# Two attention layers (windowed, then latent) with gated embeddings and RMS norms

A Trainium2 kernel in Tile, and a series of changes to it. Each change is traced through the code, then its result is given.

The kernel keeps 512 tokens in four row tiles and holds transposed activations as F32R high and low parts, so that each projection is a sum of three matmul products. Weights arrive by sync DMA in `load_w`, are split by ScalarE and GpSimd, and take rotating slots in `wp` or in the pool named by `self.wx`. `na_heads` and `mla_heads` compute scores, a softmax with its row maximum, transposed probabilities and the value product per head pair, using four PSUM tags of two banks each. `out_proj` and `gate_phase` add into the residual tiles `res`, and `rms` with `rows_to_cols` prepares the next input. Tile derives every semaphore from the reads and writes, and slot counts per tag limit how far work runs ahead.

## The inputs

The reference program's inputs, by name, type and shape:

~~~text
x: float32 [1, 512, 1024]
p: float32 [2, 1, 512, 256]
norm_g: float32 [2, 1024]
na_w_in: float32 [1, 1024, 4096]
na_rpb: float32 [1, 16, 15, 31]
na_w_out: float32 [1, 1024, 1024]
mla_w_in: float32 [1, 1024, 1696]
mla_q_norm: float32 [1, 384]
mla_w_qb: float32 [1, 384, 1536]
mla_kv_norm: float32 [1, 256]
mla_w_kvb: float32 [1, 256, 2048]
mla_w_out: float32 [1, 1024, 1024]
ple_norm: float32 [2, 1024]
ple_w_gate: float32 [2, 1024, 1024]
ple_w_proj: float32 [2, 256, 1024]
final_norm: float32 [1024]
~~~

## The kernel

This version passes the check below.

~~~python
from contextlib import ExitStack
import concourse.bass as bass
import concourse.tile as tile
from concourse import mybir
F32 = mybir.dt.float32
F32R = mybir.dt.float32r
AF = mybir.ActivationFunctionType
ALU = mybir.AluOpType
AX = mybir.AxisListType
PSUM = bass.MemoryType.PSUM
P = 128
S = 512
D = 1024
NT = S // P
KD = D // P
H = 16
EPS = 1e-6
NEG = -3.0e38
QSC = 96.0 ** -0.5
def win(t, r0, r1, off, dims):
    b = t[r0:r1]
    return bass.AP(tensor=b.tensor, offset=b.offset + off, ap=[list(b.ap[0])] + [list(d) for d in dims])
class Trunk:
    def __init__(self, tc, ctx, a, dbg=None):
        self.tc, self.nc, self.a = tc, tc.nc, a
        self.dbg = dbg or {}
        nc = self.nc
        ec = ctx.enter_context
        self.const = ec(tc.tile_pool(name="const", bufs=1))
        self.big = ec(tc.tile_pool(name="big", bufs=8))
        self.zp = ec(tc.tile_pool(name="zp", bufs=8))
        self.wp = ec(tc.tile_pool(name="wp", bufs=4))
        self.ps = ec(tc.tile_pool(name="ps", bufs=2, space=PSUM))
        self.ident = self.const.tile([P, P], F32, name="ident")
        nc.sync.dma_start(self.ident, a["ident"])
        self.half = self.const.tile([P, 1], F32, name="half")
        nc.vector.memset(self.half, -0.5)
        self.small = ec(tc.tile_pool(name="small", bufs=8))
        self.wx, self.wn, self.wxn = None, 0, 0
    def bigtile(self, name):
        return self.big.tile([P, 4, S], F32R, name=name, tag="big")
    def psum(self, tag, shape=(P, S)):
        t = self.ps.tile([P, S], F32, name="ps_" + tag, tag=tag)
        return t
    def load_w(self, ap, n, extra=False):
        nc = self.nc
        if extra:
            extra = self.wn % (3 + self.wxn) >= 3
            self.wn += 1
        pool = self.wx if extra else self.wp
        raw = self.wp.tile([P, 1024], F32, name="wraw", tag="wraw", bufs=3)
        nc.sync.dma_start(raw[:, :n], ap)
        hi = pool.tile([P, 1024], F32R, name="whi", tag="whi", bufs=self.wxn if extra else 3)
        lo = pool.tile([P, 1024], F32R, name="wlo", tag="wlo", bufs=self.wxn if extra else 3)
        nc.scalar.activation(hi[:, :n], raw[:, :n], AF.Copy)
        nc.gpsimd.tensor_tensor(out=lo[:, :n], in0=raw[:, :n], in1=hi[:, :n].bitcast(F32), op=ALU.subtract)
        return hi, lo
    def split(self, hi, lo, src, scale=1.0):
        nc = self.nc
        nc.scalar.activation(hi, src, AF.Copy, scale=scale)
        if scale == 1.0:
            nc.vector.tensor_tensor(out=lo, in0=src, in1=hi.bitcast(F32), op=ALU.subtract)
        else:
            nc.vector.scalar_tensor_tensor(lo, src, scale, hi.bitcast(F32), op0=ALU.mult, op1=ALU.subtract)
    def move(self, dst, src):
        self.nc.sync.dma_start(dst.bitcast(F32), src.bitcast(F32))
    def mms(self, out, terms):
        nc = self.nc
        n = len(terms)
        for i, (l, r) in enumerate(terms):
            nc.tensor.matmul(out, l, r, start=i == 0, stop=i == n - 1)
    def rms(self, dst, src, g, n):
        nc = self.nc
        ss = self.small.tile([P, 1], F32, name="ss", tag="ss")
        rs = self.small.tile([P, 1], F32, name="rs", tag="rs")
        nc.scalar.activation(dst, src, AF.Square, accum_out=ss)
        nc.vector.tensor_scalar(ss, ss, 1.0 / n, EPS, op0=ALU.mult, op1=ALU.add)
        nc.gpsimd.tensor_tensor(out=rs, in0=ss, in1=self.half, op=ALU.pow)
        nc.vector.scalar_tensor_tensor(dst, src, rs, g, op0=ALU.mult, op1=ALU.mult)
    def bcast(self, pool, ap, n, name, tag=None, bufs=None):
        t = pool.tile([P, n], F32, name=name, tag=tag or name, bufs=bufs or 1)
        self.nc.sync.dma_start(t, bass.AP(tensor=ap.tensor, offset=ap.offset, ap=[[0, P], [1, n]]))
        return t
    def transposes(self, blocks):
        t = self.psum("T")
        for i, b in enumerate(blocks):
            self.nc.tensor.transpose(t[:, i * P:(i + 1) * P], b, self.ident)
        return t
    def rows_to_cols(self, xn, dst):
        for g in range(2):
            t = self.transposes([xn[:, (4 * g + i) * P:(4 * g + i + 1) * P] for i in range(4)])
            hi, lo = dst(g)
            self.split(hi, lo, t.rearrange("p (a b) -> p a b", a=4))
    def proj_T(self, out, w, xT):
        whi, wlo = w
        xh, xl = xT
        t = []
        W = lambda a, k: a[:, k * P:(k + 1) * P]
        X = lambda a, k: a[k // 4][:, k % 4, :]
        t += [(W(whi, k), X(xh, k)) for k in range(KD)]
        t += [(W(whi, k), X(xl, k)) for k in range(KD)]
        t += [(W(wlo, k), X(xh, k)) for k in range(KD)]
        self.mms(out, t)
    def z_phase(self, wap, xT):
        zs = []
        for j in range(8):
            w = self.load_w(wap[j], 1024)
            ps = self.psum("mm")
            self.proj_T(ps, w, xT)
            z = self.zp.tile([P, S], F32, name="z", tag="z")
            self.nc.scalar.activation(z, ps, AF.Silu)
            zs.append(z)
        return zs
    def finish_pair(self, pool, OA, OB, z, oT, j):
        nc = self.nc
        tmp = pool.tile([P, S], F32, name="tmp", tag="tmp", bufs=1)
        u = pool.tile([P, S], F32, name="u", tag="u", bufs=2)
        nc.scalar.activation(tmp[0:64], OA[64:128], AF.Copy)
        nc.vector.tensor_tensor(out=u[0:64], in0=OA[0:64], in1=tmp[0:64], op=ALU.add)
        nc.scalar.activation(tmp[64:128], OB[0:64], AF.Copy)
        nc.vector.tensor_tensor(out=u[64:128], in0=OB[64:128], in1=tmp[64:128], op=ALU.add)
        nc.gpsimd.tensor_tensor(out=u, in0=u, in1=z, op=ALU.mult)
        hi = oT[0][j // 4][:, j % 4, :]
        lo = oT[1][j // 4][:, j % 4, :]
        nc.scalar.activation(hi, u, AF.Copy)
        nc.gpsimd.tensor_tensor(out=lo, in0=u, in1=hi.bitcast(F32), op=ALU.subtract)
    def v_split(self, vt, ps):
        src = ps.rearrange("p (g e c) -> p g e c", g=2, e=2)
        hi = win(vt, 0, P, 0, [[256, 2], [192, 2], [1, 64]])
        lo = win(vt, 0, P, 64, [[256, 2], [64, 2], [1, 64]])
        self.split(hi, lo, src)
    def na_heads(self, pool, xT, zs, oT):
        nc, a = self.nc, self.a
        xh, xl = xT
        X = lambda t, k, kt: t[k // 4][:, k % 4, kt * P:(kt + 1) * P]
        for j in range(8):
            if j % 2 == 0:
                g = j // 2
                wv = [self.load_w(a["na_v"][g, c], 1024) for c in range(2)]
                vts = []
                for kt in range(4):
                    ps = self.psum("mm")
                    W = lambda s, k: wv[k // 4][s][:, (k % 4) * 256:(k % 4 + 1) * 256]
                    t = [(X(xh, k, kt), W(0, k)) for k in range(KD)]
                    t += [(X(xl, k, kt), W(0, k)) for k in range(KD)]
                    t += [(X(xh, k, kt), W(1, k)) for k in range(KD)]
                    self.mms(ps[:, :256], t)
                    vt = pool.tile([P, S], F32R, name="vt", tag="vt", bufs=8)
                    self.v_split(vt, ps[:, :256])
                    vts.append(vt)
            wq = self.load_w(a["na_qk"][j], 1024)
            psq = self.psum("mm")
            self.proj_T(psq, wq, xT)
            sa = pool.tile([P, S], F32R, name="sa", tag="qs", bufs=4)
            sb = pool.tile([P, S], F32R, name="sb", tag="qs", bufs=4)
            nc.scalar.activation(sa[0:64], psq[0:64], AF.Copy, scale=0.125)
            nc.scalar.activation(sb[64:128], psq[64:128], AF.Copy, scale=0.125)
            nc.vector.scalar_tensor_tensor(sa[64:128], psq[0:64], 0.125, sa[0:64].bitcast(F32),
                                           op0=ALU.mult, op1=ALU.subtract)
            nc.vector.scalar_tensor_tensor(sb[0:64], psq[64:128], 0.125, sb[64:128].bitcast(F32),
                                           op0=ALU.mult, op1=ALU.subtract)
            s0 = []
            for s in (sa, sb):
                e0 = pool.tile([P, P], F32R, name="s0", tag="s0", bufs=4)
                nc.vector.tensor_copy(e0.rearrange("p (a b) -> p a b", a=2),
                                      win(s, 0, P, 0, [[448, 2], [1, 64]]).bitcast(F32))
                s0.append(e0)
            wk = self.load_w(a["na_qk"][8 + j], 1024)
            psk = self.psum("mm")
            self.proj_T(psk, wk, xT)
            da = pool.tile([P, S], F32R, name="da", tag="kd", bufs=4)
            db = pool.tile([P, S], F32R, name="db", tag="kd", bufs=4)
            kl = pool.tile([P, S], F32R, name="kl", tag="kl", bufs=2)
            nc.scalar.activation(da[0:64], psk[0:64], AF.Copy)
            nc.scalar.activation(da[64:128], psk[0:64], AF.Copy)
            nc.scalar.activation(db[64:128], psk[64:128], AF.Copy)
            nc.scalar.activation(db[0:64], psk[64:128], AF.Copy)
            nc.vector.tensor_tensor(out=kl[0:64], in0=psk[0:64], in1=da[0:64].bitcast(F32), op=ALU.subtract)
            nc.vector.tensor_tensor(out=kl[64:128], in0=psk[64:128], in1=db[64:128].bitcast(F32), op=ALU.subtract)
            O = []
            for e in range(2):
                O.append(self.na_head(pool, 2 * j + e, (sa, sb)[e], s0[e], (da, db)[e], kl, 64 * e,
                                      [vt[:, ((2 * j + e) % 4) * P:((2 * j + e) % 4 + 1) * P] for vt in vts]))
            self.finish_pair(pool, O[0], O[1], zs[j], oT, j)
    def na_head(self, pool, h, sq, s0, dk, kl, r0, vh):
        nc = self.nc
        bias = pool.tile([P, 384], F32, name="bias", tag="bias", bufs=3)
        nc.sync.dma_start(bias, self.a["na_bias"][h])
        ex = pool.tile([P, 896], F32, name="ex", tag="ex", bufs=2)
        mx = self.small.tile([P, 4], F32, name="mx", tag="mx")
        sm = self.small.tile([P, 4], F32, name="sm", tag="sm")
        rc = self.small.tile([P, 4], F32, name="rc", tag="rc")
        ecol = lambda qt: slice(0, 128) if qt == 0 else slice(256 * qt - 128, 256 * qt + 128)
        for half in range(2):
            sp = self.psum("S")
            for i in range(2):
                qt = 2 * half + i
                o = sp[:, i * 256:(i + 1) * 256]
                if qt == 0:
                    o = o.rearrange("p (a b) -> p a b", a=2)
                    lq = s0
                    K = lambda t, a, b: win(t, a, b, 0, [[384, 2], [1, P]])
                else:
                    lq = sq[:, qt * P - 64:qt * P + 64]
                    K = lambda t, a, b: t[a:b, (qt - 1) * P:(qt + 1) * P]
                nc.tensor.matmul(o, lq, K(dk, 0, P), start=True, stop=False)
                nc.tensor.matmul(o, lq[r0:r0 + 64], K(kl, r0, r0 + 64), start=False, stop=True)
            for i in range(2):
                qt = 2 * half + i
                c = slice(qt, qt + 1)
                if qt == 0:
                    for r, sc in ((slice(0, 64), slice(0, 128)), (slice(64, 128), slice(128, 256))):
                        nc.vector.tensor_tensor_reduce(out=ex[r, 0:P], in0=sp[r, sc], in1=bias[r, 0:P], scale=1.0,
                                                       scalar=NEG, op0=ALU.add, op1=ALU.max, accum_out=mx[r, c])
                else:
                    nc.vector.tensor_tensor_reduce(out=ex[:, ecol(qt)], in0=sp[:, i * 256:(i + 1) * 256],
                                                   in1=bias[:, P:], scale=1.0, scalar=NEG, op0=ALU.add, op1=ALU.max,
                                                   accum_out=mx[:, c])
            hs = slice(2 * half, 2 * half + 2)
            nc.vector.tensor_scalar(mx[:, hs], mx[:, hs], -1.0, None, op0=ALU.mult)
            for i in range(2):
                qt = 2 * half + i
                e = ex[:, ecol(qt)]
                nc.scalar.activation(e, e, AF.Exp, bias=mx[:, qt:qt + 1], accum_out=sm[:, qt:qt + 1])
            nc.vector.reciprocal(rc[:, hs], sm[:, hs])
            for i in range(2):
                qt = 2 * half + i
                e = ex[:, ecol(qt)]
                nc.gpsimd.tensor_tensor(out=e, in0=e, in1=rc[:, qt:qt + 1].to_broadcast([P, e.shape[1]]), op=ALU.mult)
        pts = []
        E = lambda qt, s: ex[:, 256 * qt - 128 + s * P:256 * qt + s * P]
        for blocks in ([(0, ex[0:64, 0:P]), (64, E(1, 0)), (192, E(1, 1)), (320, E(2, 0))],
                       [(0, E(2, 1)), (128, E(3, 0)), (256, E(3, 1)), (384, ex[64:128, 0:P])]):
            t = self.psum("T")
            for c, b in blocks:
                r = b.shape[0]
                i = self.ident[64:128, 64:128] if c == 384 else self.ident[0:r, 0:r]
                nc.tensor.transpose(t[:, c:c + r], b, i)
            ph = pool.tile([P, S], F32R, name="ph", tag="pt", bufs=8)
            pl = pool.tile([P, S], F32R, name="pl", tag="pt", bufs=8)
            self.split(ph[:, :448], pl[:, :448], t[:, :448])
            pts.append((ph, pl))
        O = self.psum("O")
        n = 0
        for kt, o, g, c in ((0, 0, 0, 0), (2, 192, 1, 0), (1, 64, 0, 192), (3, 320, 1, 256)):
            w = 192 if kt in (0, 3) else 256
            for s in pts[g]:
                nc.tensor.matmul(O[:, o:o + w], vh[kt], s[:, c:c + w], start=n == 0, stop=n == 7,
                                 skip_group_check=True)
                n += 1
        return O
    def out_proj(self, wap, oT, res, after):
        nc = self.nc
        for n in range(2):
            ws = [self.load_w(wap[n, c], 1024, extra=True) for c in range(4)]
            for t in range(NT):
                ps = self.psum("mm")
                L = lambda s, k: oT[s][k // 4][:, k % 4, t * P:(t + 1) * P]
                W = lambda s, k: ws[k // 2][s][:, (k % 2) * S:(k % 2 + 1) * S]
                m = [(L(0, k), W(0, k)) for k in range(KD)]
                m += [(L(1, k), W(0, k)) for k in range(KD)]
                m += [(L(0, k), W(1, k)) for k in range(KD)]
                self.mms(ps, m)
                r = res[t][:, n * S:(n + 1) * S]
                nc.vector.tensor_tensor(out=r, in0=ps, in1=r, op=ALU.add)
                if n == 1:
                    after(t)
    def gate_phase(self, pool, layer, hnT, res, after):
        nc, a = self.nc, self.a
        praw = self.wp.tile([P, 1024], F32, name="praw", tag="wraw", bufs=3)
        nc.sync.dma_start(praw, a["pT"][layer])
        ph = pool.tile([P, 1024], F32R, name="p_hi", tag="p_hi", bufs=1)
        pl = pool.tile([P, 1024], F32R, name="p_lo", tag="p_lo", bufs=1)
        nc.scalar.activation(ph, praw, AF.Copy)
        nc.gpsimd.tensor_tensor(out=pl, in0=praw, in1=ph.bitcast(F32), op=ALU.subtract)
        for n in range(2):
            ws = [self.load_w(a["gate"][layer, n, c], 1024, extra=True) for c in range(4)]
            wj = self.load_w(a["proj"][layer, n], 1024, extra=True)
            for t in range(NT):
                ps = self.psum("mm")
                L = lambda s, k: hnT[t][:, s * KD + k, :]
                W = lambda s, k: ws[k // 2][s][:, (k % 2) * S:(k % 2 + 1) * S]
                m = [(L(0, k), W(0, k)) for k in range(KD)]
                m += [(L(1, k), W(0, k)) for k in range(KD)]
                m += [(L(0, k), W(1, k)) for k in range(KD)]
                self.mms(ps, m)
                sg = pool.tile([P, S], F32, name="sg", tag="sg", bufs=3)
                nc.scalar.activation(sg, ps, AF.Sigmoid)
                pp = self.psum("S")
                pT = (ph, pl)
                L2 = lambda s, k: pT[s][:, k * S + t * P:k * S + (t + 1) * P]
                W2 = lambda s, k: wj[s][:, k * S:(k + 1) * S]
                m = [(L2(0, k), W2(0, k)) for k in range(2)]
                m += [(L2(1, k), W2(0, k)) for k in range(2)]
                m += [(L2(0, k), W2(1, k)) for k in range(2)]
                self.mms(pp, m)
                nc.vector.tensor_tensor(out=sg, in0=pp, in1=sg, op=ALU.mult)
                r = res[t][:, n * S:(n + 1) * S]
                nc.vector.tensor_tensor(out=r, in0=r, in1=sg, op=ALU.add)
                if n == 1:
                    after(t)
    def mla_c(self, pool, xT, cT, sets):
        nc, a = self.nc, self.a
        tok = pool.tile([P, NT, 2, 16], F32, name="tok", tag="tok", bufs=1)
        nc.sync.dma_start(tok, a["rope_tok"])
        gq = self.bcast(pool, a["q_norm"], 384, "gq")
        gkv = self.bcast(pool, a["kv_norm"], 256, "gkv")
        cs = [pool.tile([P, 672], F32, name=f"c{t}", tag="c", bufs=4) for t in range(NT)]
        xh, xl = xT
        L = lambda s, k, t: s[k // 4][:, k % 4, t * P:(t + 1) * P]
        for part, (w0, wn) in enumerate(((0, 384), (384, 288))):
            ws = [self.load_w(a["mla_c"][part][c], 2 * wn, extra=True) for c in range(4)]
            for t in range(NT):
                ps = self.psum("mm")
                W = lambda s, k: ws[k // 2][s][:, (k % 2) * wn:(k % 2 + 1) * wn]
                m = [(L(xh, k, t), W(0, k)) for k in range(KD)]
                m += [(L(xl, k, t), W(0, k)) for k in range(KD)]
                m += [(L(xh, k, t), W(1, k)) for k in range(KD)]
                self.mms(ps[:, :wn], m)
                nc.scalar.activation(cs[t][:, w0:w0 + wn], ps[:, :wn], AF.Copy)
        slab_h = pool.tile([P, S], F32R, name="slab_h", tag="slab", bufs=2)
        slab_l = pool.tile([P, S], F32R, name="slab_l", tag="slab", bufs=2)
        for t in range(NT):
            c = cs[t]
            cn = pool.tile([P, 768], F32, name="cn", tag="cn", bufs=1)
            self.rms(cn[:, 0:384], c[:, 0:384], gq, 384)
            self.rms(cn[:, 384:640], c[:, 384:640], gkv, 256)
            cos, sin = tok[:, t, 0, :], tok[:, t, 1, :]
            x1, x2 = c[:, 640:656], c[:, 656:672]
            tp = pool.tile([P, 64], F32, name="tp", tag="tp", bufs=2)
            nc.vector.memset(cn[:, 640:672], 0.0)
            nc.vector.memset(cn[:, 736:768], 0.0)
            nc.vector.tensor_tensor(out=tp[:, 0:16], in0=x1, in1=cos, op=ALU.mult)
            nc.vector.tensor_tensor(out=tp[:, 16:32], in0=x2, in1=sin, op=ALU.mult)
            nc.vector.tensor_tensor(out=tp[:, 32:48], in0=x1, in1=sin, op=ALU.mult)
            nc.vector.tensor_tensor(out=tp[:, 48:64], in0=x2, in1=cos, op=ALU.mult)
            for b in (672, 704):
                nc.vector.tensor_tensor(out=cn[:, b:b + 16], in0=tp[:, 0:16], in1=tp[:, 16:32], op=ALU.subtract)
                nc.vector.tensor_tensor(out=cn[:, b + 16:b + 32], in0=tp[:, 32:48], in1=tp[:, 48:64], op=ALU.add)
            t1 = self.transposes([cn[:, i * P:(i + 1) * P] for i in range(4)])
            self.split(cT[0][:, 0:4, t * P:(t + 1) * P], cT[1][:, 0:4, t * P:(t + 1) * P],
                       t1.rearrange("p (a b) -> p a b", a=4))
            t2 = self.transposes([cn[:, i * P:(i + 1) * P] for i in range(4, 6)])
            self.split(cT[0][:, 4, t * P:(t + 1) * P], cT[1][:, 4, t * P:(t + 1) * P], t2[:, 0:P])
            self.split(slab_h[:, t * P:(t + 1) * P], slab_l[:, t * P:(t + 1) * P], t2[:, P:2 * P])
        for st in sets:
            for s, sl in enumerate((slab_h, slab_l)):
                self.move(st["ke"][s][64:96], sl[64:96])
                self.move(st["ko"][s][0:64], sl[0:64])
                self.move(st["qo"][s][0:32], sl[0:32])
    def mla_heads(self, pool, cT, sets, zs, oT):
        nc, a = self.nc, self.a
        rc_t = pool.tile([P, S], F32, name="rope_c", tag="rope_c", bufs=1)
        rs_t = pool.tile([P, S], F32, name="rope_s", tag="rope_s", bufs=1)
        nc.sync.dma_start(rc_t, a["rope_c"])
        nc.sync.dma_start(rs_t, a["rope_s"])
        swap = [(i + 16) % 32 for i in range(32)]
        ch, cl = cT
        def qproj(out, w, o):
            W = lambda s, k: w[s][:, o + k * P:o + (k + 1) * P]
            self.mms(out, [(W(0, k), ch[:, k, :]) for k in range(3)] + [(W(0, k), cl[:, k, :]) for k in range(3)]
                     + [(W(1, k), ch[:, k, :]) for k in range(3)])
        def kproj(out, w, o):
            W = lambda s, k: w[s][:, o + k * P:o + (k + 1) * P]
            self.mms(out, [(W(0, k), ch[:, 3 + k, :]) for k in range(2)]
                     + [(W(0, k), cl[:, 3 + k, :]) for k in range(2)]
                     + [(W(1, k), ch[:, 3 + k, :]) for k in range(2)])
        for g in range(4):
            wr = self.load_w(a["mla_qr"][g], 384)
            psr = self.psum("mm")
            qproj(psr, wr, 0)
            xr = pool.tile([P, S], F32, name="xr", tag="ex", bufs=4)
            sw = pool.tile([P, S], F32, name="sw", tag="ex", bufs=4)
            nc.scalar.activation(xr, psr, AF.Copy)
            nc.vector.stream_shuffle(sw, xr, swap)
            nc.vector.tensor_tensor(out=xr, in0=psr, in1=rc_t, op=ALU.mult)
            nc.gpsimd.tensor_tensor(out=sw, in0=sw, in1=rs_t, op=ALU.mult)
            nc.gpsimd.tensor_tensor(out=xr, in0=xr, in1=sw, op=ALU.add)
            rh = pool.tile([P, S], F32R, name="rh", tag="rh", bufs=1)
            rl = pool.tile([P, S], F32R, name="rl", tag="rl", bufs=1)
            nc.scalar.activation(rh, xr, AF.Copy)
            nc.gpsimd.tensor_tensor(out=rl, in0=xr, in1=rh.bitcast(F32), op=ALU.subtract)
            wkv = self.load_w(a["mla_kv"][g], 1024)
            vts = []
            for t in range(NT):
                ps = self.psum("mm")
                L = lambda s, k: cT[s][:, 3 + k, t * P:(t + 1) * P]
                W = lambda s, k: wkv[s][:, 512 + k * 256:512 + (k + 1) * 256]
                self.mms(ps[:, :256], [(L(0, k), W(0, k)) for k in range(2)] + [(L(1, k), W(0, k)) for k in range(2)]
                         + [(L(0, k), W(1, k)) for k in range(2)])
                vt = pool.tile([P, S], F32R, name="vt", tag="vt", bufs=8)
                self.v_split(vt, ps[:, :256])
                vts.append(vt)
            wn = self.load_w(a["mla_qn"][g], 768)
            for jj in range(2):
                j = 2 * g + jj
                st = sets[j % 2]
                qe, qo, ke, ko = st["qe"], st["qo"], st["ke"], st["ko"]
                psq = self.psum("mm")
                qproj(psq, wn, jj * 384)
                for dst, r in ((qe, slice(0, 64)), (qo, slice(64, 128))):
                    self.split(dst[0][r], dst[1][r], psq[r], QSC)
                for s, rr in enumerate((rh, rl)):
                    self.move(qe[s][64:96], rr[64 * jj:64 * jj + 32])
                    self.move(qo[s][32:64], rr[64 * jj + 32:64 * jj + 64])
                psk = self.psum("mm")
                kproj(psk, wkv, jj * 256)
                for dst, r in ((ke, slice(0, 64)), (ko, slice(64, 128))):
                    self.split(dst[0][r], dst[1][r], psk[r])
                O = []
                for e in range(2):
                    hh = 2 * jj + e
                    O.append(self.mla_head(pool, (qe, qo)[e], (ke, ko)[e], (96, 128)[e],
                                           [vt[:, hh * P:(hh + 1) * P] for vt in vts]))
                self.finish_pair(pool, O[0], O[1], zs[j], oT, j)
    def mla_head(self, pool, q, k, kk, vh):
        nc = self.nc
        mx = self.small.tile([P, 4], F32, name="mx", tag="mx")
        sm = self.small.tile([P, 4], F32, name="sm", tag="sm")
        rc = self.small.tile([P, 4], F32, name="rc", tag="rc")
        ph, pl = self.bigtile("pt_hi"), self.bigtile("pt_lo")
        for qt in range(NT):
            sp = self.psum("S")
            Q = lambda s: q[s][0:kk, qt * P:(qt + 1) * P]
            K = lambda s: k[s][0:kk, :]
            self.mms(sp, [(Q(0), K(0)), (Q(0), K(1)), (Q(1), K(0))])
            c = slice(qt, qt + 1)
            nc.vector.reduce_max(mx[:, c], sp, axis=AX.X, negate=True)
            ex = pool.tile([P, S], F32, name="ex", tag="ex", bufs=4)
            nc.scalar.activation(ex, sp, AF.Exp, bias=mx[:, c], accum_out=sm[:, c])
            nc.vector.reciprocal(rc[:, c], sm[:, c])
            nc.gpsimd.tensor_tensor(out=ex, in0=ex, in1=rc[:, c].to_broadcast([P, S]), op=ALU.mult)
            t = self.transposes([ex[:, i * P:(i + 1) * P] for i in range(4)])
            self.split(ph[:, :, qt * P:(qt + 1) * P], pl[:, :, qt * P:(qt + 1) * P],
                       t.rearrange("p (a b) -> p a b", a=4))
        O = self.psum("O")
        self.mms(O, [(vh[kt], ph[:, kt, :]) for kt in range(4)] + [(vh[kt], pl[:, kt, :]) for kt in range(4)])
        return O
    def run(self):
        tc, nc, a = self.tc, self.nc, self.a
        xT = ([self.bigtile(f"xh{g}") for g in range(2)], [self.bigtile(f"xl{g}") for g in range(2)])
        def colsT(xT, t):
            return lambda g: (xT[0][g][:, :, t * P:(t + 1) * P], xT[1][g][:, :, t * P:(t + 1) * P])
        with tc.tile_pool(name="pre", bufs=4, reuse_waits="tile") as pool:
            xt = []
            for t in range(NT):
                x = pool.tile([P, D], F32, name="x", tag="x")
                nc.sync.dma_start(x, a["x"][t])
                xt.append(x)
                if t == 0:
                    g0 = self.bcast(pool, a["norm_g"][0], D, "g0")
            for t in range(NT):
                xn = pool.tile([P, D], F32, name="xn", tag="xn", bufs=2)
                self.rms(xn, xt[t], g0, D)
                self.rows_to_cols(xn, colsT(xT, t))
        zs = self.z_phase(a["na_z"], xT)
        oT = ([self.bigtile(f"oh{g}") for g in range(2)], [self.bigtile(f"ol{g}") for g in range(2)])
        with tc.tile_pool(name="na", bufs=2, reuse_waits="tile") as pool:
            self.na_heads(pool, xT, zs, oT)
        x1T = None
        with tc.tile_pool(name="dram", bufs=4, space=bass.MemoryType.DRAM) as dram:
            spill = [dram.tile([P, D], F32, name=f"spill{t}") for t in range(NT)]
            for layer in range(2):
                with tc.tile_pool(name=f"out{layer}", bufs=4, reuse_waits="tile") as pool:
                    self.wx, self.wn, self.wxn = pool, 0, 4
                    res = []
                    for t in range(NT):
                        r = pool.tile([P, D], F32, name="r", tag="r")
                        nc.sync.dma_start(r, a["x"][t] if layer == 0 else spill[t])
                        res.append(r)
                    gp = self.bcast(pool, a["ple_norm"][layer], D, "gp")
                    gn = self.bcast(pool, a["norm_g"][1] if layer == 0 else a["final_norm"], D, "gn")
                    hnT = {}
                    def norm_h(t):
                        hn = pool.tile([P, D], F32, name="hn", tag="xn", bufs=2)
                        self.rms(hn, res[t], gp, D)
                        hnT[t] = self.big.tile([P, 2 * KD, P], F32R, name="hnT", tag="big")
                        self.rows_to_cols(hn, lambda g: (hnT[t][:, 4 * g:4 * g + 4, :],
                                                         hnT[t][:, KD + 4 * g:KD + 4 * g + 4, :]))
                    self.out_proj(a["na_o"] if layer == 0 else a["mla_o"], oT, res, norm_h)
                    if layer == 0:
                        x1T = ([self.bigtile(f"x1h{g}") for g in range(2)], [self.bigtile(f"x1l{g}") for g in range(2)])
                        def done(t):
                            nc.sync.dma_start(spill[t], res[t])
                            xn = pool.tile([P, D], F32, name="x1n", tag="xn", bufs=2)
                            self.rms(xn, res[t], gn, D)
                            self.rows_to_cols(xn, colsT(x1T, t))
                    else:
                        def done(t):
                            y = pool.tile([P, D], F32, name="y", tag="xn", bufs=2)
                            self.rms(y, res[t], gn, D)
                            nc.sync.dma_start(a["out"][t], y)
                    self.gate_phase(pool, layer, hnT, res, done)
                if layer == 1:
                    break
                with tc.tile_pool(name="mla", bufs=2, reuse_waits="tile") as pool:
                    cT = [pool.tile([P, 5, S], F32R, name=f"cT{s}", tag="cT", bufs=2) for s in range(2)]
                    sets = []
                    for i in range(2):
                        sets.append({n: [pool.tile([P, S], F32R, name=f"{n}{i}{s}", tag="qk", bufs=16)
                                         for s in range(2)] for n in ("qe", "qo", "ke", "ko")})
                    with tc.tile_pool(name="mlac", bufs=2, reuse_waits="tile") as cpool:
                        self.wx, self.wn, self.wxn = cpool, 0, 2
                        self.mla_c(cpool, x1T, cT, sets)
                    zs = self.z_phase(a["mla_z"], x1T)
                    oT = ([self.bigtile(f"o1h{g}") for g in range(2)], [self.bigtile(f"o1l{g}") for g in range(2)])
                    with tc.tile_pool(name="mlah", bufs=2, reuse_waits="tile") as hpool:
                        self.mla_heads(hpool, cT, sets, zs, oT)
def trunk_kernel(tc, a):
    with ExitStack() as ctx:
        Trunk(tc, ctx, a).run()
def layouts(i):
    import numpy as np
    c = np.ascontiguousarray
    f = {}
    ord_ = np.arange(S).reshape(8, 64).T.reshape(S)
    f["x"] = c(i["x"][0][ord_].reshape(NT, P, D))
    f["pT"] = c(i["p"][:, 0][:, ord_].transpose(0, 2, 1).reshape(2, 2, P, S).transpose(0, 2, 1, 3).reshape(2, P, 1024))
    for n in ("norm_g", "ple_norm", "final_norm"):
        f[n] = c(i[n])
    f["q_norm"], f["kv_norm"] = c(i["mla_q_norm"][0]), c(i["mla_kv_norm"][0])
    def tiles(w, n):
        k, m = w.shape
        return w.reshape(k // P, P, m // n, n).transpose(2, 1, 0, 3)
    w = i["na_w_in"][0]
    f["na_qk"] = c(tiles(w[:, :2048], P).reshape(16, P, 1024))
    f["na_z"] = c(tiles(w[:, 3072:], P).reshape(8, P, 1024))
    f["na_v"] = c(tiles(w[:, 2048:3072], 256).reshape(4, P, 2, 1024).transpose(0, 2, 1, 3))
    def rows(w):
        return c(tiles(w, S).reshape(2, P, 4, 1024).transpose(0, 2, 1, 3))
    f["na_o"] = rows(i["na_w_out"][0])
    f["mla_o"] = rows(i["mla_w_out"][0])
    f["gate"] = c(np.stack([rows(i["ple_w_gate"][l]) for l in range(2)]))
    f["proj"] = c(np.stack([tiles(i["ple_w_proj"][l], S).reshape(2, P, 1024) for l in range(2)]))
    w = i["mla_w_in"][0]
    f["mla_c0"] = c(tiles(w[:, :384], 384).reshape(P, 4, 768).transpose(1, 0, 2))
    f["mla_c1"] = c(tiles(w[:, 384:672], 288).reshape(P, 4, 576).transpose(1, 0, 2))
    f["mla_z"] = c(tiles(w[:, 672:], P).reshape(8, P, 1024))
    w = i["mla_w_qb"][0].reshape(384, H, 96)
    nope = c(w[:, :, :64]).reshape(384, 1024)
    rope = c(w[:, :, 64:]).reshape(384, 512)
    f["mla_qn"] = c(tiles(nope, P).reshape(4, 2, P, 384).transpose(0, 2, 1, 3).reshape(4, P, 768))
    f["mla_qr"] = c(tiles(rope, P).reshape(4, P, 384))
    w = i["mla_w_kvb"][0].reshape(256, H, 128)
    kn = tiles(c(w[:, :, :64]).reshape(256, 1024), P).reshape(4, 2, P, 256).transpose(0, 2, 1, 3).reshape(4, P, 512)
    vv = tiles(c(w[:, :, 64:]).reshape(256, 1024), 256).reshape(4, P, 512)
    f["mla_kv"] = c(np.concatenate([kn, vv], axis=2))
    rpb = i["na_rpb"][0]
    qi = np.arange(P)[:, None]
    bias = np.full((H, P, 384), NEG, np.float32)
    def put(o, q, k):
        qr, qc, kr, kc = q % 8, q // 8, k % 8, k // 8
        st = np.clip(qc - 8, 0, 48)
        ok = (kc >= st) & (kc < st + 16)
        a0, a1 = np.broadcast_arrays(kr - qr + 7, kc - qc + 15)
        qq, ss = np.nonzero(ok)
        bias[:, qq, o + ss] = rpb[:, a0[qq, ss], a1[qq, ss]]
    put(0, np.where(qi < 64, qi, qi + 384), np.where(qi < 64, 0, 384) + np.arange(P)[None])
    put(128, qi + 64, np.arange(256)[None])
    f["na_bias"] = bias
    f["ident"] = np.eye(P, dtype=np.float32)
    inv = (1.0 / (np.float32(10000.0) ** (np.arange(0, 32, 2, dtype=np.float32) / np.float32(32)))).astype(np.float32)
    ang = (ord_.astype(np.float32)[:, None] * inv[None, :]).astype(np.float32).astype(np.float64)
    cos, sin = np.cos(ang).astype(np.float32), np.sin(ang).astype(np.float32)
    f["rope_tok"] = c(np.stack([cos, sin], 1).reshape(NT, P, 2, 16).transpose(1, 0, 2, 3))
    f["rope_c"] = c(np.tile(np.concatenate([cos.T, cos.T]), (4, 1)) * np.float32(QSC))
    f["rope_s"] = c(np.tile(np.concatenate([-sin.T, sin.T]), (4, 1)) * np.float32(QSC))
    return f, ord_
def kernel(**inputs):
    import numpy as np
    import concourse.bacc as bacc
    from concourse.bass_utils import run_bass_kernel_spmd
    arrays, ord_ = layouts({k: np.asarray(v) for k, v in inputs.items()})
    nc = bacc.Bacc("TRN2", target_bir_lowering=False, num_devices=1)
    a = {n: nc.dram_tensor(n, v.shape, mybir.dt.from_np(v.dtype), kind="ExternalInput").ap()
         for n, v in arrays.items()}
    a["out"] = nc.dram_tensor("out", (NT, P, D), F32, kind="ExternalOutput").ap()
    a["mla_c"] = [a["mla_c0"], a["mla_c1"]]
    with tile.TileContext(nc) as tc:
        trunk_kernel(tc, a)
    r = run_bass_kernel_spmd(nc, [arrays], core_ids=[0])
    out = np.empty((1, S, D), np.float32)
    out[0, ord_] = r.results[0]["out"].reshape(S, D)
    return out
~~~

## The check

Each version is built for the chip and then run in the instruction-level simulator with its race detector on. The run must end, and the outputs must be finite and agree with the reference within bounds. A version can fail by a data race (a PSUM bank conflict among them), a semaphore race, a deadlock, NaN or inf, wrong values, a read of memory that it has not written, or a refusal by the build. The simulator fills memory that was never written with NaN and refuses most reads of bytes that still belong to an earlier tile. Tile gives a tile its slot at its first write; tiles of one tag take their slots in the order in which the code first writes them, while other ready work may be reordered; a deadlock over slots is found when the kernel is built.

## Change 1, to the kernel above

~~~diff
--- before.py
+++ after.py
@@ -241,12 +241,13 @@
             self.split(ph[:, :448], pl[:, :448], t[:, :448])
             pts.append((ph, pl))
         O = self.psum("O")
+        nc.vector.memset(O[:, 448:512], 0.0)
         n = 0
         for kt, o, g, c in ((0, 0, 0, 0), (2, 192, 1, 0), (1, 64, 0, 192), (3, 320, 1, 256)):
             w = 192 if kt in (0, 3) else 256
             for s in pts[g]:
-                nc.tensor.matmul(O[:, o:o + w], vh[kt], s[:, c:c + w], start=n == 0, stop=n == 7,
-                                 skip_group_check=True)
+                nc.tensor.matmul(O[:, o:o + w], vh[kt], s[:, c:c + w], start=(kt in (0, 2) and s is pts[g][0]),
+                                 stop=n == 7, skip_group_check=True)
                 n += 1
         return O
     def out_proj(self, wap, oT, res, after):
@@ -322,7 +323,7 @@
         slab_l = pool.tile([P, S], F32R, name="slab_l", tag="slab", bufs=2)
         for t in range(NT):
             c = cs[t]
-            cn = pool.tile([P, 768], F32, name="cn", tag="cn", bufs=1)
+            cn = pool.tile([P, 768], F32, name="cn", tag="cn", bufs=2)
             self.rms(cn[:, 0:384], c[:, 0:384], gq, 384)
             self.rms(cn[:, 384:640], c[:, 384:640], gkv, 256)
             cos, sin = tok[:, t, 0, :], tok[:, t, 1, :]
~~~

The change zeroes columns 448:512 of `O`, sets `start` on the first matmul of `kt` 0 and of `kt` 2 in `na_head`, and gives `cn` two buffers. Two things are to be checked: whether every column of `O` holds the sum of all products due to it once the eight matmuls have run, and whether the second `cn` slot fits in SBUF beside the pools then open.

`O` is [128, 512] fp32, one whole 2 KiB bank. Its matmuls are written in the order `kt` 0 on columns 0:192, `kt` 2 on 192:448, `kt` 1 on 64:320, `kt` 3 on 320:512. The Trainium skill's page "PSUM — Partial Sum Buffer" states that a first matmul clears the written bits of the whole bank on its quadrants. The start on `kt` 2 clears columns 0:192 too, so `kt` 1 overwrites 64:192 and the products of `kt` 0 there are lost. That fault lies in values and shows only when the kernel runs.

The build meets the pools first. `mlac` holds `tok` 512 B, `gq` 1536, `gkv` 1024, four `c` 10752, two `whi` and two `wlo` 16384, two slabs 4096, two `tp` 512, and `cn` now 2 × 3072: 40960 B, or 40 KiB.

Open beside it are `big` 64, `zp` 16, `wp` 36 and `mla` 52 KiB, which is 168 of the 208 KiB usable per partition. `ident` alone takes 512 B of the other 40, and `small` takes more, so `mlac` cannot be placed.

Verdict: the build refuses it.

Result: the version was refused by the build.

~~~text
ValueError: Not enough space for pool "mlac" with 40 kb per partition, max_allocated=0 in MemoryType.SB. There was 38.0625 kb per partition left
  Pool allocated at kernel.py:503
  line 581, in kernel: trunk_kernel(tc, a)
  line 511, in trunk_kernel: with ExitStack() as ctx:
~~~

## Change 2, to the kernel above

~~~diff
--- before.py
+++ after.py
@@ -36,7 +36,7 @@
         self.half = self.const.tile([P, 1], F32, name="half")
         nc.vector.memset(self.half, -0.5)
         self.small = ec(tc.tile_pool(name="small", bufs=8))
-        self.wx, self.wn, self.wxn = None, 0, 0
+        self.wx, self.wn = None, 0
     def bigtile(self, name):
         return self.big.tile([P, 4, S], F32R, name=name, tag="big")
     def psum(self, tag, shape=(P, S)):
@@ -45,13 +45,13 @@
     def load_w(self, ap, n, extra=False):
         nc = self.nc
         if extra:
-            extra = self.wn % (3 + self.wxn) >= 3
+            extra = self.wn % 7 >= 3
             self.wn += 1
         pool = self.wx if extra else self.wp
         raw = self.wp.tile([P, 1024], F32, name="wraw", tag="wraw", bufs=3)
         nc.sync.dma_start(raw[:, :n], ap)
-        hi = pool.tile([P, 1024], F32R, name="whi", tag="whi", bufs=self.wxn if extra else 3)
-        lo = pool.tile([P, 1024], F32R, name="wlo", tag="wlo", bufs=self.wxn if extra else 3)
+        hi = pool.tile([P, 1024], F32R, name="whi", tag="whi", bufs=4 if extra else 3)
+        lo = pool.tile([P, 1024], F32R, name="wlo", tag="wlo", bufs=4 if extra else 3)
         nc.scalar.activation(hi[:, :n], raw[:, :n], AF.Copy)
         nc.gpsimd.tensor_tensor(out=lo[:, :n], in0=raw[:, :n], in1=hi[:, :n].bitcast(F32), op=ALU.subtract)
         return hi, lo
@@ -241,12 +241,13 @@
             self.split(ph[:, :448], pl[:, :448], t[:, :448])
             pts.append((ph, pl))
         O = self.psum("O")
+        nc.vector.memset(O[:, 448:512], 0.0)
         n = 0
         for kt, o, g, c in ((0, 0, 0, 0), (2, 192, 1, 0), (1, 64, 0, 192), (3, 320, 1, 256)):
             w = 192 if kt in (0, 3) else 256
             for s in pts[g]:
-                nc.tensor.matmul(O[:, o:o + w], vh[kt], s[:, c:c + w], start=n == 0, stop=n == 7,
-                                 skip_group_check=True)
+                nc.tensor.matmul(O[:, o:o + w], vh[kt], s[:, c:c + w], start=(kt in (0, 2) and s is pts[g][0]),
+                                 stop=n == 7, skip_group_check=True)
                 n += 1
         return O
     def out_proj(self, wap, oT, res, after):
@@ -309,7 +310,7 @@
         xh, xl = xT
         L = lambda s, k, t: s[k // 4][:, k % 4, t * P:(t + 1) * P]
         for part, (w0, wn) in enumerate(((0, 384), (384, 288))):
-            ws = [self.load_w(a["mla_c"][part][c], 2 * wn, extra=True) for c in range(4)]
+            ws = [self.load_w(a["mla_c"][part][c], 2 * wn) for c in range(4)]
             for t in range(NT):
                 ps = self.psum("mm")
                 W = lambda s, k: ws[k // 2][s][:, (k % 2) * wn:(k % 2 + 1) * wn]
@@ -322,7 +323,7 @@
         slab_l = pool.tile([P, S], F32R, name="slab_l", tag="slab", bufs=2)
         for t in range(NT):
             c = cs[t]
-            cn = pool.tile([P, 768], F32, name="cn", tag="cn", bufs=1)
+            cn = pool.tile([P, 768], F32, name="cn", tag="cn", bufs=2)
             self.rms(cn[:, 0:384], c[:, 0:384], gq, 384)
             self.rms(cn[:, 384:640], c[:, 384:640], gkv, 256)
             cos, sin = tok[:, t, 0, :], tok[:, t, 1, :]
~~~

The change fixes `load_w`'s cycle at seven and its extra slots at four, loads `mla_c` weights without `extra`, zeroes a strip of `O`, changes its `start` flags, and doubles `cn`. Two things are to be checked: whether the `whi` and `wlo` slots suffice for the weights `mla_c` holds together, and whether partial sums in `O` survive each matmul issued with `start` set.

In `mla_c`, `ws` now takes four `whi` and four `wlo` tiles from `wp`, where `extra` is False and each tag has three slots. Every `t` reads all of `ws`, so `ws[0]` to `ws[2]` stay held until the matmuls of `t` = 3 have run.

The fourth `hi` gets its slot when `nc.scalar.activation(hi[:, :n], raw[:, :n], AF.Copy)` writes it, and all three are taken. The group of `t` = 0 can run `W(0, k)` for `k` 0 to 5, but `k` = 6 reads `ws[3][0]`. The group of `t` = 1 can take the second `mm` slot and stops at the same term. Neither reaches its evacuation, so `t` = 2 has no `mm` slot and `t` = 3 never starts. No `whi` slot is freed, and the circle is closed.

The `O` flags are a second fault: the start on `kt` 2 clears the whole bank's bits, and `kt` 1 overwrites the `kt` 0 products in columns 64:192. Only values show that, while the slots are settled at build. `mlac` itself is 24 KiB and fits.

Verdict: it deadlocks.

Result: the version deadlocked.

~~~text
DeadlockException: Deadlock detected!
Tile whi_3509 (needed by I-3511, InstActivation from kernel.py::55) is waiting for a slot of tag 'whi' (without tag= or offset=, a tile's tag is its name) of pool 'wp' (bufs=3); all of that tag's slots are held by whi_3491, whi_3497, whi_3503.
Tile wraw_3629 (needed by I-3630, InstDMACopy from kernel.py::52) is waiting for a slot of tag 'wraw' (without tag= or offset=, a tile's tag is its name) of pool 'wp' (bufs=3); all of that tag's slots are held by wraw_3507, wraw_3617, wraw_3623.
Tile ps_mm_3565 (needed by I-3566, InstMatmult from kernel.py::71) is waiting for a slot of tag 'mm' of pool 'ps' (bufs=2); all of that tag's slots are held by ps_mm_3513, ps_mm_3539.
If the tiles on a line above must be live at the same time, raise bufs= for their tag or give some of them another tag.
[cut]
~~~

## Change 3, to the kernel above

~~~diff
--- before.py
+++ after.py
@@ -505,7 +505,7 @@
                     zs = self.z_phase(a["mla_z"], x1T)
                     oT = ([self.bigtile(f"o1h{g}") for g in range(2)], [self.bigtile(f"o1l{g}") for g in range(2)])
                     with tc.tile_pool(name="mlah", bufs=2, reuse_waits="tile") as hpool:
-                        self.mla_heads(hpool, cT, sets, zs, oT)
+                        last = self.mla_heads(hpool, cT, sets, zs, oT)
 def trunk_kernel(tc, a):
     with ExitStack() as ctx:
         Trunk(tc, ctx, a).run()
@@ -576,7 +576,7 @@
          for n, v in arrays.items()}
     a["out"] = nc.dram_tensor("out", (NT, P, D), F32, kind="ExternalOutput").ap()
     a["mla_c"] = [a["mla_c0"], a["mla_c1"]]
-    with tile.TileContext(nc) as tc:
+    with tile.TileContext(nc, schedule_with_timeline_sim=True) as tc:
         trunk_kernel(tc, a)
     r = run_bass_kernel_spmd(nc, [arrays], core_ids=[0])
     out = np.empty((1, S, D), np.float32)
~~~

The change stores the return value of `mla_heads` in `last` and builds the `TileContext` with `schedule_with_timeline_sim=True`. Two things are to be checked: whether the order chosen under that option still lets every tile obtain its slot and keeps every dependency, and whether nothing in `run` or after it depends on the value of `last`.

The slot counts are fixed by `bufs`, and the new keyword alters none. Taken in code order, `big` with 8 slots holds `xT` and `oT` (4 + 4), then `oT` and `hnT`, then `hnT` and `x1T`, whose first writes in `done` follow the last read of `oT` in `out_proj`. In `mla_heads` at most four outputs and two probability tiles are live at once in that order. `z` uses 8 of 8, `qk` 16 of 16, `O` 2 of 2. `out_proj`, `gate_phase` and `mla_c` keep at most three weights in `wp`, with the rest in `self.wx`. In code order no other tag has more tiles live at once than slots.

A tile waiting for a slot therefore waits only for instructions earlier in the code, and data dependencies point the same way. Tiles of one tag are first written in code order, so reordering ready work closes no circle. The waits come from the tracked reads and writes, whichever order is chosen.

`mla_heads` ends without a return statement, so `last` is None. The assignment is the only line that names `last`; layer 1 then runs `out_proj` and `gate_phase` and leaves at `break`. `trunk_kernel` discards what `run` returns.

Verdict: it passes the check.

Result: the version passed the check.

## Change 4, to the kernel above

~~~diff
--- before.py
+++ after.py
@@ -322,7 +322,7 @@
         slab_l = pool.tile([P, S], F32R, name="slab_l", tag="slab", bufs=2)
         for t in range(NT):
             c = cs[t]
-            cn = pool.tile([P, 768], F32, name="cn", tag="cn", bufs=1)
+            cn = pool.tile([P, 768], F32, name="cn", tag="cn", bufs=2)
             self.rms(cn[:, 0:384], c[:, 0:384], gq, 384)
             self.rms(cn[:, 384:640], c[:, 384:640], gkv, 256)
             cos, sin = tok[:, t, 0, :], tok[:, t, 1, :]
~~~

The change gives the tile `cn` in `mla_c` two buffers in place of one. Two things are to be checked: whether the larger `mlac` pool fits in SBUF beside the other pools open at that point, and whether every column of `cn` that `transposes` reads is written in the same iteration, whichever slot the tile takes.

Per partition, `mlac` holds `tok` 512 B, `gq` 1536, `gkv` 1024, four `c` of 2688, two `whi` and two `wlo` of 4096, two slabs of 2048, two `tp` of 256 and the `cn` slots of 3072. With one `cn` this is 37888 B, 37 KiB; with two it is 40960 B, 40 KiB. The Trainium skill's page "SBUF — State Buffer" gives about 208 KiB usable on trn2. When `mlac` is opened, `big` holds 8 × 8 KiB, `zp` 8 × 2, `wp` 9 × 4, and `mla` two `cT` of 10 plus sixteen `qk` of 2, together 168 KiB. `ident` takes 0.5 KiB of the remaining 40 and `small` takes more, so less than 39.5 KiB is left and 40 KiB does not fit.

The columns are in order. The two `rms` calls write 0:384 and 384:640, the memsets write 640:672 and 736:768, and the loop `for b in (672, 704):` writes 672:736. All six blocks that `transposes` reads are written in the same iteration, in whichever slot. The kernel breaks on space alone.

Verdict: the build refuses it.

Result: the version was refused by the build.

~~~text
ValueError: Not enough space for pool "mlac" with 40 kb per partition, max_allocated=0 in MemoryType.SB. There was 38.0625 kb per partition left
  Pool allocated at kernel.py:502
  line 580, in kernel: trunk_kernel(tc, a)
  line 510, in trunk_kernel: with ExitStack() as ctx:
~~~

## Change 5, to the kernel above

~~~diff
--- before.py
+++ after.py
@@ -345,9 +345,9 @@
             self.split(slab_h[:, t * P:(t + 1) * P], slab_l[:, t * P:(t + 1) * P], t2[:, P:2 * P])
         for st in sets:
             for s, sl in enumerate((slab_h, slab_l)):
-                self.move(st["ke"][s][64:96], sl[64:96])
-                self.move(st["ko"][s][0:64], sl[0:64])
-                self.move(st["qo"][s][0:32], sl[0:32])
+                nc.sync.dma_start(st["ke"][s][64:96], sl[64:96])
+                nc.sync.dma_start(st["ko"][s][0:64], sl[0:64])
+                nc.sync.dma_start(st["qo"][s][0:32], sl[0:32])
     def mla_heads(self, pool, cT, sets, zs, oT):
         nc, a = self.nc, self.a
         rc_t = pool.tile([P, S], F32, name="rope_c", tag="rope_c", bufs=1)
@@ -369,8 +369,8 @@
             wr = self.load_w(a["mla_qr"][g], 384)
             psr = self.psum("mm")
             qproj(psr, wr, 0)
-            xr = pool.tile([P, S], F32, name="xr", tag="ex", bufs=4)
-            sw = pool.tile([P, S], F32, name="sw", tag="ex", bufs=4)
+            xr = pool.tile([P, S], F32, name="xr", tag="xr", bufs=1)
+            sw = pool.tile([P, S], F32, name="sw", tag="sw", bufs=1)
             nc.scalar.activation(xr, psr, AF.Copy)
             nc.vector.stream_shuffle(sw, xr, swap)
             nc.vector.tensor_tensor(out=xr, in0=psr, in1=rc_t, op=ALU.mult)
~~~

The change replaces `move` in `mla_c` by direct `nc.sync.dma_start` calls on the F32R tiles, and gives `xr` and `sw` their own tags with one buffer each. Two things are to be checked: whether a DMA from `slab_h` and `slab_l` without the F32 bitcast is allowed on the sync queue, and whether the `xr` and `sw` slots fit in SBUF and free up for each `g`.

`slab_h`, `slab_l` and the `qk` tiles are declared `F32R`. `move` passed `dst.bitcast(F32)` and `src.bitcast(F32)`, so both sides were plain fp32. The new lines pass the F32R slices themselves, starting with `nc.sync.dma_start(st["ke"][s][64:96], sl[64:96])`. The Trainium skill's page "DMA: Bandwidth & Descriptors" states that a float32r source is read as float32, so that a float32r destination always casts, and that a casting DMA belongs to GpSimd's queue, which is enforced at build time. These calls are on the sync queue and count as casts.

`xr` and `sw` free up for each `g`, since their last reads come before the next `g` writes them. Their space is a second fault. `mlah` needs `rope_c` 2, `rope_s` 2, `ex` 8, `rh` 2, `rl` 2, `vt` 16, `tmp` 2 and `u` 4, which is 38 KiB, and the new tags raise it to 42. The open pools leave less than 40 of 208 KiB. `mla_c` is traced before `mlah` is opened, so the DMA is met first.

Verdict: the build refuses it.

Result: the version was refused by the build.

~~~text
ValueError: only gpsimd can initiate dmas that cast (dtypes that differ, or float32r to float32r), but attempted to cast in_=AP(tensor=Tile(name='slab_h_3729', shape=VecI64([128, 512]), dtype=dt.float32r, base_partition=0, manual_sbuf_range=None, manual_base_name=None, donated_from=None), offset=32768, ap=[[512, 32], [1, 512]], const_val=None, runtime_checks=(), dep_tracking_offset=None) to out=AP(tensor=Tile(name='ke00_3448', shape=VecI64([128, 512]), dtype=dt.float32r, base_partition=0, manual_sbuf_range=None, manual_base_name=None, donated_from=None), offset=32768, ap=[[512, 32], [1, 512]], const_val=None, runtime_checks=(), dep_tracking_offset=None)
  line 580, in kernel: trunk_kernel(tc, a)
  line 511, in trunk_kernel: Trunk(tc, ctx, a).run()
  line 504, in run: self.mla_c(cpool, x1T, cT, sets)
[cut]
~~~

## Change 6, to the kernel above

~~~diff
--- before.py
+++ after.py
@@ -44,14 +44,11 @@
         return t
     def load_w(self, ap, n, extra=False):
         nc = self.nc
-        if extra:
-            extra = self.wn % (3 + self.wxn) >= 3
-            self.wn += 1
         pool = self.wx if extra else self.wp
         raw = self.wp.tile([P, 1024], F32, name="wraw", tag="wraw", bufs=3)
         nc.sync.dma_start(raw[:, :n], ap)
-        hi = pool.tile([P, 1024], F32R, name="whi", tag="whi", bufs=self.wxn if extra else 3)
-        lo = pool.tile([P, 1024], F32R, name="wlo", tag="wlo", bufs=self.wxn if extra else 3)
+        hi = pool.tile([P, 1024], F32R, name="whi", tag="whi", bufs=4 if extra else 3)
+        lo = pool.tile([P, 1024], F32R, name="wlo", tag="wlo", bufs=4 if extra else 3)
         nc.scalar.activation(hi[:, :n], raw[:, :n], AF.Copy)
         nc.gpsimd.tensor_tensor(out=lo[:, :n], in0=raw[:, :n], in1=hi[:, :n].bitcast(F32), op=ALU.subtract)
         return hi, lo
~~~

The change removes the counter from `load_w`, so that each `extra` load takes `whi` and `wlo` from `self.wx`, and sets four buffers for extra loads. Two things are to be checked: whether four slots per tag cover all the weights `gate_phase` holds together in `ws` and `wj`, and whether the larger `whi` and `wlo` allotment in the `mlac` pool fits in SBUF.

For each `n`, `gate_phase` makes four `ws` loads and one `wj` load, all from `self.wx`, so five `hi` tiles pass through four `whi` slots. `wj` waits for `ws[0]`, whose last readers are the `ps` matmuls of `t` = 3. Those matmuls never read `wj`: the groups of `t` = 0, 1 and 2 go through the Sigmoid into the three `sg` slots, and the group of `t` = 3 fills an `mm` slot. `ws[0]` is then released and `wj` takes its slot. Four slots are fewer than five tiles, but the wait is not circular.

In `mla_c` each load now draws from `cpool`, and `bufs=4` gives `whi` and `wlo` 4 × 4096 B each, 32 KiB together where `self.wxn` = 2 gave 16. The other tiles are `tok` 512 B, `gq` 1536, `gkv` 1024, `c` 10752, slabs 4096, `cn` 3072 and `tp` 512, or 21 KiB. `mlac` therefore needs 53 KiB.

Beside it `big` 64, `zp` 16, `wp` 36 and `mla` 52 KiB take 168 of the 208 usable, and `ident` and `small` take part of the other 40. The pool cannot be placed.

Verdict: the build refuses it.

Result: the version was refused by the build.

~~~text
ValueError: Not enough space for pool "mlac" with 53 kb per partition, max_allocated=0 in MemoryType.SB. There was 38.0625 kb per partition left
  Pool allocated at kernel.py:499
  line 577, in kernel: trunk_kernel(tc, a)
  line 507, in trunk_kernel: with ExitStack() as ctx:
~~~

## Change 7, to the kernel above

~~~diff
--- before.py
+++ after.py
@@ -401,8 +401,8 @@
                 for dst, r in ((qe, slice(0, 64)), (qo, slice(64, 128))):
                     self.split(dst[0][r], dst[1][r], psq[r], QSC)
                 for s, rr in enumerate((rh, rl)):
-                    self.move(qe[s][64:96], rr[64 * jj:64 * jj + 32])
-                    self.move(qo[s][32:64], rr[64 * jj + 32:64 * jj + 64])
+                    nc.sync.dma_start(qe[s][64:96], rr[64 * jj:64 * jj + 32])
+                    nc.sync.dma_start(qo[s][32:64], rr[64 * jj + 32:64 * jj + 64])
                 psk = self.psum("mm")
                 kproj(psk, wkv, jj * 256)
                 for dst, r in ((ke, slice(0, 64)), (ko, slice(64, 128))):
@@ -462,7 +462,7 @@
             spill = [dram.tile([P, D], F32, name=f"spill{t}") for t in range(NT)]
             for layer in range(2):
                 with tc.tile_pool(name=f"out{layer}", bufs=4, reuse_waits="tile") as pool:
-                    self.wx, self.wn, self.wxn = pool, 0, 4
+                    self.wx = pool
                     res = []
                     for t in range(NT):
                         r = pool.tile([P, D], F32, name="r", tag="r")
@@ -500,7 +500,6 @@
                         sets.append({n: [pool.tile([P, S], F32R, name=f"{n}{i}{s}", tag="qk", bufs=16)
                                          for s in range(2)] for n in ("qe", "qo", "ke", "ko")})
                     with tc.tile_pool(name="mlac", bufs=2, reuse_waits="tile") as cpool:
-                        self.wx, self.wn, self.wxn = cpool, 0, 2
                         self.mla_c(cpool, x1T, cT, sets)
                     zs = self.z_phase(a["mla_z"], x1T)
                     oT = ([self.bigtile(f"o1h{g}") for g in range(2)], [self.bigtile(f"o1l{g}") for g in range(2)])
~~~

The change copies `rh` and `rl` with direct `nc.sync.dma_start` calls instead of `move`, sets only `self.wx` in `run`, and drops the `mlac` assignment. Two things are to be checked: whether the sync queue accepts these F32R copies without the bitcast, and whether `load_w`, with `self.wxn` as initialised, has enough slots for the weights `out_proj`, `gate_phase` and `mla_c` hold together.

`rh`, `rl`, `qe` and `qo` are `F32R` tiles. `move` bitcast both sides to `F32` before its copy, and the calls in `mla_c` still do. In `mla_heads` the new line `nc.sync.dma_start(qe[s][64:96], rr[64 * jj:64 * jj + 32])` hands over F32R on both sides. A float32r source is read as float32, so a float32r destination makes the DMA a cast, and casting DMAs may only be issued from GpSimd. The sync queue is refused this copy at build time, at `g` = 0, `jj` = 0, `s` = 0.

`self.wxn` keeps its initial 0, so `self.wn % (3 + self.wxn) >= 3` compares a remainder of at most 2 and is False on every load. All weights then share the three `whi` slots of `wp`. `out_proj` keeps four in `ws`: its group of `t` = 0 needs `ws[3]`, which waits for a slot that `ws[0]` gives up only after `t` = 3. That is a second fault, a deadlock, but slots are settled on leaving the `TileContext`, after `mla_heads` has been traced. The DMA call raises first.

Verdict: the build refuses it.

Result: the version was refused by the build.

~~~text
ValueError: only gpsimd can initiate dmas that cast (dtypes that differ, or float32r to float32r), but attempted to cast in_=AP(tensor=Tile(name='rh_4194', shape=VecI64([128, 512]), dtype=dt.float32r, base_partition=0, manual_sbuf_range=None, manual_base_name=None, donated_from=None), offset=0, ap=[[512, 32], [1, 512]], const_val=None, runtime_checks=(), dep_tracking_offset=None) to out=AP(tensor=Tile(name='qe00_3444', shape=VecI64([128, 512]), dtype=dt.float32r, base_partition=0, manual_sbuf_range=None, manual_base_name=None, donated_from=None), offset=32768, ap=[[512, 32], [1, 512]], const_val=None, runtime_checks=(), dep_tracking_offset=None)
  line 579, in kernel: trunk_kernel(tc, a)
  line 510, in trunk_kernel: Trunk(tc, ctx, a).run()
  line 507, in run: self.mla_heads(hpool, cT, sets, zs, oT)
[cut]
~~~
